# A change to a kernel

A Trainium2 kernel in raw Bass. Each change is traced through the code before it is run; then its result is given, and at the end why.

## The inputs

From the reference program:

~~~python
D_MODEL = 1024
BATCH = 1
SEQ = 512
DEPTH = 2
GLA_HEADS = 4
GLA_DK = 64
GLA_DV = 128
GLA_GATE_RANK = 16
GLA_GATE_TEMP = 16.0
GLA_CHUNK = 64
NSA_HEADS = 8
NSA_KV_GROUPS = 2
NSA_HPG = NSA_HEADS // NSA_KV_GROUPS
NSA_DH = 64
NSA_CMP_BLOCK = 32
NSA_CMP_STRIDE = 16
NSA_CMP_HIDDEN = 128
NSA_SEL_BLOCK = 64
NSA_TOPN = 16
NSA_WINDOW = 512
NSA_QBLOCK = 128
NSA_BRANCHES = 3
SGU_WIDTH = 2 * D_MODEL
SGU_GROUPS = 8
SGU_CHUNK = 128
FFN_HIDDEN = 4 * D_MODEL
NORM_EPS = 1e-6
NEG_BIG = -1e30
POS_BIG = 1e30
EVEN_PROJ_SIZES = (GLA_HEADS * GLA_DK, GLA_HEADS * GLA_DK, GLA_HEADS * GLA_DV, GLA_GATE_RANK, GLA_HEADS * GLA_DV, NSA_HEADS * NSA_DH, NSA_KV_GROUPS * NSA_DH, NSA_KV_GROUPS * NSA_DH, NSA_KV_GROUPS * NSA_DH, NSA_KV_GROUPS * NSA_DH, NSA_KV_GROUPS * NSA_DH, NSA_KV_GROUPS * NSA_DH, NSA_HEADS * NSA_BRANCHES)
EVEN_PROJ_WIDTH = sum(EVEN_PROJ_SIZES)
EVEN_MIX_WIDTH = GLA_HEADS * GLA_DV + NSA_HEADS * NSA_DH
DEPTH_2 = 1
GRID_W = 64
HEAD_DIM = 64
def setup_inputs(seed=0):
    out = dict(first_inputs(seed))
    for name, value in second_inputs(seed + 1).items():
        if name != "x":
            out[name + "_2"] = value
    return out
def setup_inputs(seed=0):
    import zlib
    import numpy as np
    out = dict(_drawn_inputs(seed))
    spreads = {}
    factors = {'nsa_gate_b': 4.689,
     'o_ln_g': 3.8,
     'o_ln_b': 22.564,
     'ln0_b_2': 2.8,
     'b_in_2': 8.0,
     'na_rpb_2': 42.814,
     'swa_sink_2': 64.0,
     'b_out_2': 3.355,
     'ln1_b_2': 2.782,
     'b_ff1_2': 6.871,
     'b_ff2_2': 3.332,
     'ln2_b_2': 2.795}
    for name, (base, spread) in spreads.items():
        noise = np.random.default_rng([zlib.crc32(name.encode()), seed]).standard_normal(out[name].shape)
        drawn = base * np.exp(spread * noise) if base else spread * noise
        out[name] = jnp.asarray(drawn.astype(out[name].dtype))
    for name, factor in factors.items():
        out[name] = (out[name] * factor).astype(out[name].dtype)
    return out
~~~

## The kernel

This version passes the check below. Parts that the changes do not touch are left out, as marked.

~~~python
from contextlib import ExitStack
import numpy as np
import concourse.bass as bass
from concourse import mybir
F32 = mybir.dt.float32
F32R = mybir.dt.float32r
BF16 = mybir.dt.bfloat16
ACT = mybir.ActivationFunctionType
ALU = mybir.AluOpType
AX = mybir.AxisListType
P = 128
T = 512
TB = T // P
D = 1024
KC = D // P
FF = 4 * D
RING = 4
AHEAD = 3
NEG = -1e30
# ... lines 20 to 29 stand in the diff
for _name, _n in STAGES:
    BASE[_name] = NP
# ... lines 32 to 38 left out
CON, NC = {}, 0
# ... lines 40 to 43 left out
ITEM, NI = {}, 0
for _name, _n in [("prep0", 8), ("gla", 4), ("nsa", 4), ("sgu", 16), ("ln0", 8), ("na", 4), ("swa", 4), ("mixed", 8), ("ln1", 8)]:
    ITEM[_name] = NI
    NI += _n
UNITS = []
# ... lines 49 to 53 left out
U_NA = len(UNITS)
# ... lines 55 to 68 left out
def panel_reader(n):
    for name, first, count in [(s, BASE[s], c) for s, c in STAGES]:
        if first <= n < first + count:
            i = n - first
            if name.startswith("ffn"):
                return "act" if i % 16 < 8 else "dve"
            if name == "sgu_in":
# ... lines 76 to 82 stand in the diff
    _r = panel_reader(_n)
    for _e in READS:
        READS[_e].append(READS[_e][-1] + (_r == _e))
# ... lines 86 to 93 stand in the diff
        sems = {}
        def sem(name):
            if name not in sems:
                sems[name] = ctx.enter_context(nc.semaphore(name))
            return sems[name]
        place = [16512]
# ... lines 100 to 107 left out
        raw = keep("raw", [P, RING, KC * P])
        ring = keep("ring", [P, RING, 2, KC * P], F32R)
# ... lines 110 to 115 stand in the diff
        vecs = keep("vecs", [P, NV])
        cons = keep("cons", [P, NC])
# ... lines 118 to 120 left out
        stat = keep("stat", [P, 16, 16])
# ... lines 122 to 124 left out
        def at(name, shape, kb, dt=F32):
            assert shared + int(kb * 1024) + int(np.prod(shape[1:])) * 4 <= nc.sbuf_usable_end, name
            return nc.alloc_sbuf_tensor_at(name, shape, dt, offset=shared + int(kb * 1024))
        xb = at("xb", [P, KC, 2, T], 0, F32R)
        acc = at("acc", [P, KC, T], 32)
# ... lines 130 to 140 left out
        g_r = at("g_r", [P, 4, T], 64)
        n_q = at("n_q", [P, 4, T], 16)
# ... lines 143 to 153 stand in the diff
        c_w2 = at("c_w2", [P, 2, HD], 78.75)
        c_pos = at("c_pos", [P, 2, CMP_BLOCK], 79.25)
        g_wg = at("g_wg", [16, 2 * P], 80)
        n_gate = at("n_gate", [P, TB, 24], 79.5)
        n_p = at("n_p", [P, 2, T], 48)
        n_pt = at("n_pt", [P, 2, T], 52)
        n_o = at("n_o", [P, TB, 8, HD], 56)
# ... lines 161 to 181 left out
        ps = [ctx.enter_context(nc.psum_tensor(f"ps{i}", [P, T], F32)) for i in range(8)]
        ident = cons[:, CON["ident"]:CON["ident"] + P]
# ... lines 184 to 189 left out
        hi_done, lo_done = sem("hi_done"), sem("lo_done")
        panel_done = sem("panel_done")
        taken = {"act": sem("act_taken"), "dve": sem("dve_taken")}
        setup = sem("setup")
        def act_split(act, n, more=0, panels_more=0):
            m = n + AHEAD
            if m >= NP:
                return
            act.wait_ge(landed[m % RING], 16 * (m // RING + 1) + more)
            if m >= RING:
                act.wait_ge(panel_done, m - RING + 1 + panels_more)
            nc.scalar.activation(ring[:, m % RING, 0], raw[:, m % RING], ACT.Copy).then_inc(hi_done, 1)
        def dve_split(dve, n, more=0):
            m = n + AHEAD
            if m >= NP:
                return
            dve.wait_ge(hi_done, m + 1 + more)
# ... lines 207 to 216 stand in the diff
                pe_free(pe, n, free_more)
            pe.wait_ge(lo_done, n + 1 + more)
            bank = ps[BANK[n]] if bank is None else bank
            blocks = list(blocks)
            for i, k in enumerate(blocks):
                if ready is not None:
                    pe.wait_ge(ready[0], ready[1] + k + 1)
                for w, xx in ((0, 0), (0, 1), (1, 0)):
                    mm = nc.tensor.matmul(bank[:, :], ring[:, n % RING, w, k * P:(k + 1) * P], operand[:, k, xx],
                                          start=(i == 0 and w == 0 and xx == 0),
                                          stop=(i == len(blocks) - 1 and w == 1))
            if last:
                mm.then_inc(panel_done, 1)
# ... lines 230 to 237 left out
            act.wait_ge(sem("xf_ready"), i + 1)
# ... lines 239 to 241 left out
            nc.gpsimd.tensor_tensor(dst[:, 1], src, dst[:, 0].bitcast(F32), ALU.subtract).then_inc(sem("xlo_ready"), 1)
        def xf_free(dve, i):
            if i >= 4:
                dve.wait_ge(sem("xlo_ready"), i - 3)
        def item_ready(name):
            return (sem("xlo_ready"), ITEM[name])
        def act_square(act, i, k, src):
            if 8 * i + k >= 2:
                act.wait_ge(sem("sq_summed"), 8 * i + k - 1)
            nc.scalar.activation(sq[:, k % 2], src, ACT.Square).then_inc(sem("sq_ready"), 1)
        def act_squares(act, i, src, wait=None):
# ... lines 253 to 257 left out
        def act_sd(act, i, eps, src=None):
# ... lines 259 to 268 left out
        def pe_square(pe, i, k):
            pe.wait_ge(sem("sq_ready"), 8 * i + k + 1)
            pe_sum(pe, sq[:, k % 2], k).then_inc(sem("sq_summed"), 1)
# ... lines 272 to 282 left out
            mm.then_inc(sem("spread"), 1)
# ... lines 284 to 287 left out
            dve.wait_ge(sem("spread"), SPREAD[name] + 1)
# ... lines 289 to 301 left out
            dve.wait_ge(sem("spread"), SPREAD[name] + 1)
# ... lines 303 to 308 left out
                    .then_inc(sem("xf_ready"), 1)
# ... lines 310 to 347 left out
        def act_items(act, name, dst, src, n=KC, first=0):
            for k in range(n):
                act_item(act, ITEM[name] + k, dst[:, first + k], src(ITEM[name] + k))
        def pool_items(pool, name, dst, src, n=KC, first=0):
# ... lines 352 to 367 left out
        def dve_ln(dve, chain, m, name, g, src=h):
# ... lines 369 to 371 left out
            dve.wait_ge(sem("spread"), SPREAD[f"mean{m}"] + 1)
# ... lines 373 to 382 left out
                                               op0=ALU.mult, op1=ALU.mult).then_inc(sem("xf_ready"), 1)
# ... lines 384 to 386 left out
                act.wait_ge(sem("xf_ready"), i + 1)
# ... lines 388 to 513 left out
                pe.wait_ge(sem("at_out"), u_)
# ... lines 515 to 530 left out
        def pe_attention(pe, first, last, probs, turned, beside=None):
            for i in range(first, last + 2):
                if i < last:
                    pe_scores(pe, i)
                if beside is not None:
                    beside(i - first)
                if first <= i - 1 < last:
                    pe_turn(pe, i - 1, probs)
                if i - 2 >= first:
                    pe_values(pe, i - 2, turned)
        NMAX, SUM, SINK, DEN, REC, WGT = range(6)
        def act_attention(act, first, last, probs, turned, beside=None):
            for i in range(first, last + 2):
                if i < last:
                    kind, g, p, t, k0, nk, head = UNITS[i]
                    s = i % 4
                    act.wait_ge(sem("at_max"), i + 1)
                    if i >= 2:
                        act.wait_ge(sem("at_turn"), i - 1)
                    src = a_s[:, i % 2, 0:nk] if kind == "na" else ps[4 + i % 2][:, 0:nk]
                    nc.scalar.activation(probs[:, i % 2, 0:nk], src, ACT.Exp, bias=stat[:, NMAX, s:s + 1],
                                         accum_out=stat[:, SUM, s:s + 1]).then_inc(sem("at_probs"), 1)
                    if kind == "swa":
                        nc.scalar.activation(stat[:, SINK, s:s + 1], col("sink", head), ACT.Exp,
                                             bias=stat[:, NMAX, s:s + 1]).then_inc(sem("at_sink"), 1)
                if first <= i - 1 < last:
                    nk = UNITS[i - 1][5]
                    act.wait_ge(sem("at_turn"), i)
                    if i >= 3:
                        act.wait_ge(sem("at_values"), i - 2)
                    nc.scalar.activation(turned[:, (i - 1) % 2, 0:nk], ps[6 + (i - 1) % 2][:, 0:nk], ACT.Copy)\
                        .then_inc(sem("at_turned"), 1)
                if beside is not None:
                    beside(i - first)
        def dve_attention(dve, chain, first, last, o, beside=None):
            for i in range(first, last + 2):
# ... lines 567 to 587 left out
                if i - 2 >= first:
                    w = i - 2
                    kind, g, p, t, k0, nk, head = UNITS[w]
                    s = w % 4
                    dve.wait_ge(sem("at_values"), w + 1)
                    den = stat[:, SUM, s:s + 1]
                    if kind == "swa":
                        dve.wait_ge(sem("at_sink"), w - U_SWA + 1)
                        chain(nc.vector.tensor_tensor(stat[:, DEN, s:s + 1], den, stat[:, SINK, s:s + 1], ALU.add))
                        den = stat[:, DEN, s:s + 1]
                    chain(nc.vector.reciprocal(stat[:, REC, s:s + 1], den))
                    res = ps[2][:, 0:HD]
                    dst = o[:, t, head]
# ... lines 601 to 608 stand in the diff
                        nc.vector.tensor_scalar(dst, res, stat[:, REC, s:s + 1], None, ALU.mult)\
                            .then_inc(sem("at_out"), 1)
                if beside is not None:
                    beside(i - first)
        def pe_outs(pe, o, count, wait):
            pe.wait_ge(*wait)
            for k in range(4):
                i = count + k
                if i >= 2:
                    pe.wait_ge(sem("xf_out"), i - 1)
                for t in range(TB):
                    mm = nc.tensor.transpose(ps[4 + i % 2][:, t * P:(t + 1) * P], o[:, t, k * P:(k + 1) * P], ident)
                mm.then_inc(sem("outs_turned"), 1)
        def dve_outs(dve, name, count, scale=None):
            for k in range(4):
                i = ITEM[name] + k
                xf_free(dve, i)
                dve.wait_ge(sem("outs_turned"), count + k + 1)
                bank = ps[4 + (count + k) % 2][:, :]
                if scale is None:
                    ins = nc.vector.tensor_copy(xf[:, i % 4], bank)
# ... lines 630 to 632 left out
                ins.then_inc(sem("xf_ready"), 1)
                dve.wait_ge(sem("xf_ready"), i + 1)
                dve.sem_inc(sem("xf_out"), 1)
# ... lines 636 to 650 left out
                pe.wait_ge(sem("v_done"), v - 1)
# ... lines 652 to 658 left out
                .then_inc(sem("v_done"), 1)
        M0, M2 = BASE["mix0_in"], BASE["mix2_in"]
        block = ctx.enter_context(nc.Block())
        @block.sync
        def _(sp):
# ... lines 664 to 669 left out
            def turn(first):
                for s in range(RING):
                    sp.wait_ge(lo_done, first + s - RING + 1)
# ... lines 673 to 676 left out
            for n in range(NP // RING * RING, NP):
                sp.wait_ge(lo_done, n - RING + 1)
                sp.dma_start(raw[:, n % RING], stream[n]).then_inc(landed[n % RING], 16)
# ... lines 680 to 682 left out
            sp.wait_ge(sem("stored"), 16 * KC)
        @block.gpsimd
# ... lines 685 to 708 stand in the diff
            pool.memset(acc[:, :, :], 0.0).then_inc(sem("acc_zero"), 1)
            pool_residual(pool, 1)
            pool.wait_ge(sem("h_ready"), 2 * KC)
            pool.dma_start(gb[:, :, :], ln_gb).then_inc(sem("sgu_in"), 16)
            pool.dma_start(wst[:, :, :], w_s).then_inc(sem("wst_in"), 16)
            pool.dma_start(bs[:, :], b_s).then_inc(sem("sgu_in"), 16)
# ... lines 715 to 717 left out
            for t in range(TB):
                pool.wait_ge(sem("vn_ready"), t + 1)
                if t == 0:
                    pool.wait_ge(sem("sgu_in"), 32)
# ... lines 722 to 758 left out
        def _(pe):
# ... lines 760 to 775 left out
                pe.wait_ge(sem("v_done"), 4)
# ... lines 777 to 799 left out
                        pe.wait_ge(sem("gla_out_taken"), 2 * (t - 2) + odd + 1)
# ... lines 801 to 812 left out
            for i in range(23):
# ... lines 814 to 825 left out
                        gla_increment(c)
# ... lines 827 to 888 stand in the diff
            pe_spread(pe, "post1")
            B = BASE["sgu_in"]
# ... lines 891 to 898 left out
            pe_pair(pe, B, (sem("pre_lo"), KC), lambda k: pe_square(pe, 4, k))
# ... lines 900 to 931 left out
                             (sem("xlo_ready"), ITEM["sgu"] + KC * half) if k == 0 else None)
# ... lines 933 to 936 left out
            pe_ffn(pe, "ffn1", (sem("pre_lo"), 2 * KC), lambda k: pe_square(pe, 6, k), norm=7)
# ... lines 938 to 948 left out
            pe.wait_ge(sem("v_done"), 10)
# ... lines 950 to 965 left out
            pe_outs(pe, a_o[:, :, :, :].rearrange("p t h d -> p t (h d)"), 8, (sem("at_out"), U_SWA))
            pe.wait_ge(sem("xf_out"), 12)
            pe.wait_ge(sem("v_done"), 11)
# ... lines 969 to 973 left out
            pe_outs(pe, w_o[:, :, :, :].rearrange("p t h d -> p t (h d)"), 12, (sem("at_out"), NU))
# ... lines 975 to 994 left out
        def _(act):
# ... lines 996 to 1004 left out
            def copy_out(n, dst, func=ACT.Copy, **kw):
                act.wait_ge(panel_done, n + 1)
                return nc.scalar.activation(dst, ps[BANK[n]][:, :], func, **kw).then_inc(taken["act"], 1)
# ... lines 1008 to 1042 left out
                        .then_inc(sem("gla_out_taken"), 1)
            for i in range(23):
# ... lines 1045 to 1083 left out
                if i == 19:
                    act.wait_ge(sem("gla_ssq"), TB)
# ... lines 1086 to 1112 stand in the diff
            act_ffn(act, "ffn0", norm=3)
            act.wait_ge(sem("corrected"), 1)
# ... lines 1115 to 1118 left out
            for i in range(2 * KC):
                act_split(act, B + i)
                act.wait_ge(taken["dve"], READS["dve"][B + i + 1])
                if i >= 2:
                    act.wait_ge(sem("vt_turn"), i - 1)
                nc.scalar.activation(sq[:, i % 2], xf[:, 2 + i % 2], ACT.Gelu_apprx_tanh).then_inc(sem("v_gelu"), 1)
# ... lines 1125 to 1166 left out
            def beside(i, first, count, take):
                if i < NA_UNITS:
                    for b in blocks_beside(i, count, NA_UNITS):
                        if b % KC == 0:
                            act_split(act, first + b // KC)
                        if b % KC == KC - 1:
                            take(b // KC)
# ... lines 1174 to 1204 left out
                act.wait_ge(sem("xf_ready"), i + 1)
                nc.scalar.activation(h[:, k], tile(i), ACT.Identity, bias=col("ln2_b", k)).then_inc(sem("y_ready"), 1)
        @block.vector
        def _(dve):
# ... lines 1209 to 1257 left out
                dve.wait_ge(sem("gla_out_taken"), 2 * t + 2)
# ... lines 1259 to 1261 left out
            def gla_norm(t):
                v = g_o[:, t].rearrange("p (h d) -> p h d", h=4)
                nc.vector.tensor_tensor(v, v, stat[:, 4, 4 * t:4 * t + 4].unsqueeze(2).to_broadcast([P, 4, P]),
                                        ALU.mult).then_inc(sem("gla_o_ready"), 1)
            for i in range(23):
# ... lines 1267 to 1275 left out
                    for c in range(2 * (i - 12), min(2 * (i - 12) + 2, 2 * TB - 1)):
                        gla_step(c)
# ... lines 1278 to 1283 stand in the diff
                    for t in range(TB):
                        gla_norm(t)
# ... lines 1286 to 1350 stand in the diff
            dve.wait_ge(sem("acc_zero"), 1)
            dve_ffn(dve, "ffn0")
# ... lines 1353 to 1369 left out
                    dve.wait_ge(sem("spread"), SPREAD["pre2"] + 1)
# ... lines 1371 to 1399 left out
            dve.wait_ge(sem("sgu_in"), 32)
# ... lines 1401 to 1409 left out
                nc.vector.tensor_tensor(u[:, k], u[:, k], sq[:, k % 2], ALU.mult).then_inc(sem("xf_ready"), 1)
# ... lines 1411 to 1443 left out
            def beside(i, first, count):
                if i < NA_UNITS:
                    for b in blocks_beside(i, count, NA_UNITS):
                        if b % KC == 0:
                            dve_split(dve, first + b // KC)
# ... lines 1449 to 1481 left out
                    .then_inc(sem("xf_ready"), 1)
# ... lines 1483 to 1485 left out
            for k in range(KC):
                dve_split(dve, B + k)
                dve.wait_ge(panel_done, B + k + 1)
                nc.vector.tensor_tensor(h[:, k], h[:, k], ps[(B + k) % 4][:, :], ALU.add).then_inc(taken["dve"], 1)
            dve_ln(dve, chain, 1, "ln1", "ln1_g")
            for k in range(KC):
                dve.wait_ge(sem("ln_h"), KC + k + 1)
                ins = nc.vector.tensor_scalar(acc[:, k], h[:, k], ALPHA, col("b_ff2", k), ALU.mult, ALU.add)
            chain(ins)
            dve_ffn(dve, "ffn2")
            dve_ln(dve, chain, 2, None, "ln2_g", acc)
def packed(inputs):
    f = {k: np.asarray(v) for k, v in inputs.items()}
    def panels(w, cols=None):
# ... lines 1500 to 1505 stand in the diff
    def ffn(w1, w2):
        parts = []
        for g in range(FF // D):
            parts += [panels(w1[:, g * D:(g + 1) * D]), panels(w2[g * D:(g + 1) * D])]
        return parts
    r = np.arange
    w = f["e_w_in"][0]
    misc = np.concatenate([1024 + r(32), 2832 + r(24), 2728 + r(72)])
    even = np.concatenate([misc, r(0, 1024), r(1040, 1552), paired(1552), r(2064, 2832)])
    w2 = f["w_in_2"][0]
    two = np.concatenate([r(0, 1536), paired(1536), r(2048, 2304)])
    gates = np.concatenate([np.concatenate([2304 + c * P + r(P), 3328 + c * P + r(P)]) for c in range(KC)])
    gp = panels(w2, gates)
# ... lines 1519 to 1525 stand in the diff
        return v.reshape(-1, P).T
    gate_b = np.zeros((P, 1), np.float32)
# ... lines 1528 to 1556 left out
        for half in (0, ROPE_HALF):
            rope[hd + half:hd + half + ROPE_HALF, 0] = np.cos(ang).T
            rope[hd + half:hd + half + ROPE_HALF, 1] = np.sin(ang).T
    pos = np.tile(f["nsa_cmp_pos"][0].transpose(2, 0, 1), (2, 1, 1))
# ... lines 1561 to 1565 left out
        row, cc = divmod(p, NA_W)
# ... lines 1567 to 1590 left out
~~~

## The check

Each version is built for the chip and then run in the instruction-level simulator with its race detector on. The run must end, and the outputs must be finite and agree with the reference within bounds. A version can fail by a data race, a semaphore race, a deadlock, NaN or inf, wrong values, a read of memory that it has not written, or a refusal by the build. The simulator fills memory that was never written with NaN and refuses most reads of bytes that still belong to an earlier tile. The race detector takes semaphore waits and drains, with what follows from them, as order. Queue order serves between TensorE's matmuls and transposes, except in the row-tile case below; on another engine it does not order a compute instruction's write after an earlier compute instruction's read, whatever the distance. It also counts as data races, when nothing orders them, two engines on one PSUM bank and 32-partition quadrant, reads included; two matmuls from different row tiles of one tiling mode into one bank and quadrant; and two Pool instructions in which different Q7 cores both read or both write the same 16 partitions, the cores being counted from each operand's start partition. A wait on an engine's compute instruction covers its earlier compute instructions. Most reads of SBUF or PSUM bytes last written under another tensor's name are refused, padding included.

## Change 1, to the kernel above

~~~diff
--- before.py
+++ after.py
@@ -20,10 +20,12 @@
 HD = 64
 GLA_CHUNK = 64
 CMP_BLOCK, CMP_STRIDE, N_CMP = 32, 16, 31
+CMP_STEP = 8
+CMP_STEPS = 2 * CMP_BLOCK // CMP_STEP
 NA_W, NA_ROWS, NA_KW = 64, 8, 16
 ROPE_HALF = 8
 ALPHA = float(2.0 ** 0.25)
-STAGES = [("mix0_in", 23), ("mix0_out", 8), ("ffn0", 64), ("sgu_in", 32), ("sgu_out", 16), ("ffn1", 64),
+STAGES = [("mix0_in", 23), ("mix0_gla", 4), ("mix0_nsa", 4), ("ffn0", 64), ("sgu_in", 32), ("sgu_out", 16), ("ffn1", 64),
           ("mix2_in", 18), ("mix2_gate", 16), ("mix2_branch", 8),
           ("mix2_out", 8), ("ffn2", 64)]
 BASE, NP = {}, 0
@@ -76,7 +78,7 @@
                 return "dve"
             if name == "sgu_out":
                 return "act" if i < 8 else "dve"
-            return "dve" if name in ("mix2_branch", "mix2_out") else "act"
+            return "dve" if name in ("mix0_nsa", "mix2_branch", "mix2_out") else "act"
     raise AssertionError(n)
 READS = {"act": [0], "dve": [0]}
 for _n in range(NP):
@@ -86,8 +88,15 @@
 NA_UNITS = U_SWA - U_NA
 BESIDE = set(range(BASE["mix2_in"] + 12, BASE["mix2_branch"]))
 BANK = [n % 2 if n in BESIDE else n % 4 for n in range(NP)]
+BANKS = [{b} for b in BANK]
+for _j in range(4):
+    BANKS[BASE["mix0_gla"] + _j] = {0, 1}
+    BANKS[BASE["mix0_nsa"] + _j] = {2 * (_j % 2), 2 * (_j % 2) + 1}
 def blocks_beside(i, count, units):
     return range(i * count * KC // units, (i + 1) * count * KC // units)
+CMP_AT = {"blocks": 0, "hidden": 2, "gelu": 31, "turn": 33, "copy": 34, "kv": 35, "kv_copy": 36}
+SCORE_AT = (38, 45)
+OUT_AT = (52, 55, 58)
 NA_END = [next(i for i in range(NA_UNITS) if KC * c + KC - 1 in blocks_beside(i, 6, NA_UNITS)) for c in range(6)]
 def build(nc, stream, x, vec, con, rope, cmp_pos, cmp_w1, cmp_w2, gate_w, ln_gb, w_s, b_s, rpb, out, stop=None):
     with ExitStack() as ctx:
@@ -110,6 +119,7 @@
         xf_at = place[0]
         xf = keep("xf", [P, 4, T])
         sq = keep("sq", [P, 2, T])
+        diag_at = place[0]
         diag = keep("diag", [P, TB, P])
         rs = keep("rs", [P, T])
         misc = keep("misc", [P, T])
@@ -143,11 +153,13 @@
         n_c = at("n_c", [P, 2, T], 72)
         n_k = at("n_k", [P, 2, T], 24)
         n_v = at("n_v", [P, 2, TB, P], 28)
-        c_w1 = [at("c_w1k", [P, CMP_BLOCK, P], 32), at("c_w1v", [P, CMP_BLOCK, P], 48)]
-        c_bl = at("c_bl", [P, 2, CMP_BLOCK, 32], 64)
-        c_s = at("c_s", [P, 2, TB, 4, 32], 32)
-        c_e = at("c_e", [P, 2, TB, 4, 32], 36)
-        c_pt = at("c_pt", [P, 2, TB, P], 40)
+        c_w1 = at("c_w1", [P, 2, CMP_STEP, P], 64)
+        c_bl = nc.alloc_sbuf_tensor_at("c_bl", [P, 2, CMP_STEP, 2 * 32], F32, offset=diag_at)
+        c_hg = at("c_hg", [HD, 2, P], 81)
+        c_s = at("c_s", [P, 2, TB, 4, 32], 64)
+        c_e = at("c_e", [P, 2, TB, 4, 32], 68)
+        c_pt = at("c_pt", [P, 2, TB, P], 72)
+        c_x = at("c_x", [P, 8, HD], 64)
         c_g = at("c_g", [P, 2, 2, 32], 76)
         c_kc = at("c_kc", [P, 32], 76.5)
         c_vbd = at("c_vbd", [P, 2, 4, HD], 76.75)
@@ -207,10 +219,11 @@
             nc.vector.tensor_tensor(ring[:, m % RING, 1], raw[:, m % RING], ring[:, m % RING, 0].bitcast(F32),
                                     ALU.subtract).then_inc(lo_done, 1)
         def pe_free(pe, n, more=0):
-            before = [m for m in range(max(0, n - 8), n) if BANK[m] == BANK[n]]
-            if before:
-                r = panel_reader(before[-1])
-                pe.wait_ge(taken[r], READS[r][before[-1] + 1] + more)
+            for bank in sorted(BANKS[n]):
+                before = [m for m in range(max(0, n - 8), n) if bank in BANKS[m]]
+                if before:
+                    r = panel_reader(before[-1])
+                    pe.wait_ge(taken[r], READS[r][before[-1] + 1] + more)
         def pe_panel(pe, n, operand, ready=None, more=0, free_more=0, blocks=range(KC), bank=None, free=True,
                      last=True):
             if free:
@@ -601,8 +614,13 @@
                     if kind in ("sel", "win"):
                         gate = n_gate[:, t, 3 * head + (1 if kind == "sel" else 2):3 * head + (2 if kind == "sel" else 3)]
                         chain(nc.vector.tensor_tensor(stat[:, WGT, s:s + 1], stat[:, REC, s:s + 1], gate, ALU.mult))
-                        if w >= 1:
-                            dve.wait_ge(sem("at_out"), w)
+                        if kind == "sel":
+                            nc.vector.tensor_scalar(dst, res, stat[:, WGT, s:s + 1], None, ALU.mult)\
+                                .then_inc(sem("at_out"), 1)
+                            if beside is not None:
+                                beside(i - first)
+                            continue
+                        dve.wait_ge(sem("at_out"), w)
                         nc.vector.scalar_tensor_tensor(out=dst, in0=res, scalar=stat[:, WGT, s:s + 1], in1=dst,
                                                        op0=ALU.mult, op1=ALU.add).then_inc(sem("at_out"), 1)
                     else:
@@ -685,24 +703,32 @@
         def _(pool):
             chain = Chain(pool, "pool_chain")
             pool.dma_start(g_wg[:, :], gate_w).then_inc(sem("gate_w_in"), 16)
-            pool.dma_start(c_w2[:, :, :], cmp_w2).then_inc(sem("cmp_in0"), 16)
-            pool.dma_start(c_pos[:, :, :], cmp_pos).then_inc(sem("cmp_in0"), 16)
+            pool.dma_start(c_w2[:, :, :], cmp_w2).then_inc(sem("cmp_in"), 16)
+            pool.dma_start(c_pos[:, :, :], cmp_pos).then_inc(sem("cmp_in"), 16)
             pool.memset(g_at[:, :, :, :], 0.0)
             pool.memset(g_ke[:, :, :, :, :], 0.0).then_inc(sem("gla_zero"), 1)
             pool_items(pool, "prep0", xa, tile)
+            pool.wait_ge(sem("spread"), 1)
+            pool.memset(c_bl[:, :, :, :], 0.0).then_inc(sem("cmp_zero"), 1)
+            pool.memset(c_vbd[:, :, :, :], 0.0).then_inc(sem("cmp_zero"), 1)
             pool.wait_ge(sem("gla_scores_out"), 8)
+            pool.wait_ge(sem("cmp_zero"), 2)
             for r in (0, HD):
                 v = g_at[r:r + HD, :, :, r:r + HD].rearrange("p a t i -> p (a t) i")
                 pool.affine_select(out=v, in_=v, compare_op=ALU.is_ge, fill=0.0, base=0,
                                    pattern=[[0, 4 * TB], [1, HD]], channel_multiplier=-1)\
                     .then_inc(sem("gla_masked"), 1)
-            pool.wait_ge(sem("gla_out_taken"), 2 * TB)
-            pool.dma_start(c_w1[0][:, :, :], cmp_w1[0]).then_inc(sem("cmp_in0"), 16)
-            pool.wait_ge(sem("outs_turned"), 4)
-            pool.dma_start(c_w1[1][:, :, :], cmp_w1[1]).then_inc(sem("cmp_in1"), 16)
+            pool.wait_ge(sem("xf_ready"), ITEM["gla"] + 4)
+            def load_w1(q):
+                i, first = divmod(q * CMP_STEP, CMP_BLOCK)
+                pool.dma_start(c_w1[:, q % 2], cmp_w1[i][:, first:first + CMP_STEP])\
+                    .then_inc(sem(f"cmp_w1_in{q % 2}"), 16)
+            load_w1(0)
+            load_w1(1)
             pool_items(pool, "gla", xb, tile, 4)
-            pool.memset(c_g[:, :, :, :], 0.0).then_inc(sem("cmp_zero"), 1)
-            pool.memset(c_vbd[:, :, :, :], 0.0).then_inc(sem("cmp_zero"), 1)
+            for q in range(2, CMP_STEPS):
+                pool.wait_ge(sem("cmp_hidden"), q - 1)
+                load_w1(q)
             pool_items(pool, "nsa", xb, tile, 4, 4)
             pool_residual(pool, 0)
             pool.wait_ge(sem("h_ready"), KC)
@@ -827,62 +853,115 @@
                 if i in (16, 17):
                     gla_output(2 * (i - 16))
                     gla_output(2 * (i - 16) + 1)
+                if i == 19:
+                    pe.wait_ge(sem("gla_out_taken"), 2 * TB)
+                    for t in range(TB):
+                        mm = nc.tensor.transpose(ps[4][:, t * P:(t + 1) * P], misc[:, t * P:(t + 1) * P], ident)
+                    mm.then_inc(sem("gates_turned"), 1)
+            pe.wait_ge(sem("gates_out"), 1)
             pe.wait_ge(sem("gla_out_taken"), 2 * TB)
             pe_value(pe, 20)
             pe_outs(pe, g_o, 0, (sem("gla_o_ready"), TB))
             pe_value(pe, 22)
-            pe.wait_ge(sem("xf_out"), 4)
-            for i in range(2):
-                pe.wait_ge(sem(f"cmp_in{i}"), 16 if i else 48)
-                pe.wait_ge(sem("cmp_blocks"), i + 1)
+            def gla_out_block(b):
+                n, k = BASE["mix0_gla"] + b // KC, b % KC
+                if k == 0:
+                    pe_free(pe, n)
+                    pe.wait_ge(lo_done, n + 1)
+                    if b == 0:
+                        pe.wait_ge(sem("xlo_ready"), ITEM["gla"] + 4)
+                for w, xx in ((0, 0), (0, 1), (1, 0)):
+                    mm = nc.tensor.matmul(ps[k // 4][:, :], ring[:, n % RING, w, k * P:(k + 1) * P],
+                                          xb[:, k % 4, xx], start=(k % 4 == 0 and w == 0 and xx == 0),
+                                          stop=(k % 4 == 3 and w == 1))
+                if k == KC - 1:
+                    mm.then_inc(panel_done, 1)
+            def cmp_hidden(q):
+                pe.wait_ge(sem("cmp_blocks"), q + 1)
+                pe.wait_ge(sem(f"cmp_w1_in{q % 2}"), 16 * (q // 2 + 1))
+                i, first = divmod(q * CMP_STEP, CMP_BLOCK)
+                for pos in range(CMP_STEP):
+                    mm = nc.tensor.matmul(ps[3][0:HD, i * P:(i + 1) * P], c_bl[:, q % 2, pos], c_w1[:, q % 2, pos],
+                                          start=(first + pos == 0), stop=(first + pos == CMP_BLOCK - 1))
+                mm.then_inc(sem("cmp_hidden"), 1)
+            def cmp_turn():
+                pe.wait_ge(sem("cmp_gelu"), 1)
+                for i in range(2):
+                    mm = nc.tensor.transpose(ps[3][:, i * HD:(i + 1) * HD], c_hg[:, i], ident[0:HD, 0:HD])
+                mm.then_inc(sem("cmp_turned"), 1)
+            def cmp_kv():
+                pe.wait_ge(sem("cmp_copied"), 1)
                 for g in range(2):
-                    for pos in range(CMP_BLOCK):
-                        mm = nc.tensor.matmul(ps[2 * i + g][:, 0:N_CMP], c_w1[i][HD * g:HD * g + HD, pos],
-                                              c_bl[HD * g:HD * g + HD, i, pos, 0:N_CMP], start=(pos == 0),
-                                              stop=(pos == CMP_BLOCK - 1))
-                    mm.then_inc(sem("cmp_hidden"), 1)
-            pe.wait_ge(sem("cmp_gelu"), 4)
-            for g in range(2):
-                mm = nc.tensor.matmul(ps[4][HD * g:HD * g + HD, 0:32], c_w2[:, 0], c_g[:, 0, g], start=True, stop=True)
-            mm.then_inc(sem("cmp_kv"), 1)
-            for g in range(2):
-                for j in range(4):
-                    mm = nc.tensor.matmul(ps[5][32 * j:32 * j + 32, g * HD:(g + 1) * HD], c_g[:, 1, g], c_w2[:, 1],
-                                          start=True, stop=True)
-            mm.then_inc(sem("cmp_kv"), 1)
-            pe.wait_ge(sem("cmp_kv_ready"), 2)
-            for g in range(2):
+                    mm = nc.tensor.matmul(ps[3][HD * g:HD * g + HD, 0:32], c_w2[:, 0], c_g[:, 0, g], start=True,
+                                          stop=True)
+                for g in range(2):
+                    for j in range(4):
+                        mm = nc.tensor.matmul(ps[3][32 * j:32 * j + 32, P + g * HD:P + (g + 1) * HD], c_g[:, 1, g],
+                                              c_w2[:, 1], start=True, stop=True)
+                mm.then_inc(sem("cmp_kv"), 1)
+            def cmp_score(g):
+                if g == 0:
+                    pe.wait_ge(sem("cmp_kv_ready"), 1)
+                else:
+                    pe.wait_ge(sem("cmp_probs_turned"), 1)
                 r = slice(HD * g, HD * g + HD)
                 for t in range(TB):
                     for j in range(4):
-                        mm = nc.tensor.matmul(ps[6 + g][:, (4 * t + j) * 32:(4 * t + j + 1) * 32],
+                        mm = nc.tensor.matmul(ps[3][:, (4 * t + j) * 32:(4 * t + j + 1) * 32],
                                               n_q[r, j, t * P:(t + 1) * P], c_kc[r, :], start=True, stop=True)
                 mm.then_inc(sem("cmp_scores"), 1)
-            for t in range(TB):
-                mm = nc.tensor.transpose(ps[t % 2][:, t * P:(t + 1) * P], misc[:, t * P:(t + 1) * P], ident)
-            mm.then_inc(sem("gates_turned"), 1)
-            for g in range(2):
+            def cmp_turn_probs(g):
                 pe.wait_ge(sem("cmp_probs"), g + 1)
                 for t in range(TB):
-                    mm = nc.tensor.transpose(ps[2 + g][:, t * P:(t + 1) * P],
+                    mm = nc.tensor.transpose(ps[3][:, t * P:(t + 1) * P],
                                              c_e[:, g, t].rearrange("p h c -> p (h c)"), ident)
-                mm.then_inc(sem("cmp_turn"), 1)
-            for g in range(2):
-                pe.wait_ge(sem("cmp_turned"), g + 1)
-                for t in range(TB):
-                    i = 4 * g + t
-                    if i >= 2:
-                        pe.wait_ge(sem("cmp_out_taken"), i - 1)
-                    nc.tensor.matmul(ps[4 + i % 2][:, 0:256], c_pt[:, g, t],
-                                     c_vbd[:, g].rearrange("p h d -> p (h d)"), start=True, stop=True)\
-                        .then_inc(sem("cmp_out"), 1)
-            pe.wait_ge(sem("cmp_out_taken"), 8)
-            pe_attention(pe, 0, U_NA, n_p, n_pt)
-            pe_outs(pe, n_o[:, :, :, :].rearrange("p t h d -> p t (h d)"), 4, (sem("at_out"), U_NA))
-            for k in range(KC):
-                pe_panel(pe, BASE["mix0_out"] + k, xb, item_ready("gla") if k == 0 else None)
-                if k >= 1:
-                    pe_square(pe, 1, k - 1)
+                mm.then_inc(sem("cmp_probs_turn"), 1)
+            def cmp_output(t):
+                pe.wait_ge(sem("cmp_probs_turned"), 2)
+                if t >= 1:
+                    pe.wait_ge(sem("cmp_out_taken"), t)
+                for g in range(2):
+                    mm = nc.tensor.matmul(ps[3][:, 256 * g:256 * g + 256], c_pt[:, g, t],
+                                          c_vbd[:, g].rearrange("p h d -> p (h d)"), start=True, stop=True)
+                mm.then_inc(sem("cmp_out"), 1)
+            def beside_nsa(i):
+                if i % 2 == 0 and i < U_NA:
+                    gla_out_block(i // 2)
+                q, part = divmod(i - CMP_AT["hidden"], 4)
+                if part == 0 and 0 <= q < CMP_STEPS:
+                    cmp_hidden(q)
+                if i == CMP_AT["turn"]:
+                    cmp_turn()
+                if i == CMP_AT["kv"]:
+                    cmp_kv()
+                for g in range(2):
+                    if i == SCORE_AT[g]:
+                        cmp_score(g)
+                    if i == SCORE_AT[g] + 4:
+                        cmp_turn_probs(g)
+                if i in OUT_AT:
+                    cmp_output(OUT_AT.index(i))
+            pe.wait_ge(sem("xf_out"), 4)
+            pe.wait_ge(sem("v_done"), 6)
+            pe_attention(pe, 0, U_NA, n_p, n_pt, beside_nsa)
+            cmp_output(TB - 1)
+            pe_outs(pe, n_o[:, :, :, :].rearrange("p t h d -> p t (h d)"), 4, (sem("cmp_added"), TB))
+            for j in range(4):
+                n = BASE["mix0_nsa"] + j
+                pe_free(pe, n)
+                pe.wait_ge(lo_done, n + 1)
+                for k in range(KC):
+                    if j == 0 and k < 4:
+                        pe.wait_ge(sem("xlo_ready"), ITEM["nsa"] + k + 1)
+                    for w, xx in ((0, 0), (0, 1), (1, 0)):
+                        mm = nc.tensor.matmul(ps[2 * (j % 2) + k // 4][:, :], ring[:, n % RING, w, k * P:(k + 1) * P],
+                                              xb[:, 4 + k % 4, xx], start=(k % 4 == 0 and w == 0 and xx == 0),
+                                              stop=(k % 4 == 3 and w == 1))
+                mm.then_inc(panel_done, 1)
+                if j >= 1:
+                    pe_square(pe, 1, 2 * j - 2)
+                    pe_square(pe, 1, 2 * j - 1)
+            pe_square(pe, 1, KC - 2)
             pe_square(pe, 1, KC - 1)
             pe_spread(pe, "post0")
             pe_ffn(pe, "ffn0", (sem("pre_lo"), 0), lambda k: pe_square(pe, 2, k), norm=3)
@@ -1086,27 +1165,38 @@
                     nc.scalar.activation(stat[:, 1, 0:16], stat[:, 0, 0:16], ACT.Sqrt, scale=1.0 / P,
                                          bias=con_col("eps6")).then_inc(sem("gla_sd"), 1)
             act_items(act, "gla", xb, tile, 4)
-            act.wait_ge(sem("cmp_zero"), 2)
-            for i in range(2):
+            def beside_nsa(i):
+                j, part = divmod(i, 16)
+                n = BASE["mix0_gla"] + j
+                if part == 0 and j < 4:
+                    act_split(act, n)
+                if part == 15:
+                    act.wait_ge(panel_done, n + 1)
+                    nc.scalar.activation(acc[:, 2 * j], ps[0][:, :], ACT.Copy)
+                    nc.scalar.activation(acc[:, 2 * j + 1], ps[1][:, :], ACT.Copy).then_inc(taken["act"], 1)
+                if i == CMP_AT["gelu"]:
+                    act.wait_ge(sem("cmp_hidden"), CMP_STEPS)
+                    nc.scalar.activation(c_hg[:, :, :], ps[3][0:HD, 0:2 * P].rearrange("p (i d) -> p i d", i=2),
+                                         ACT.Gelu_apprx_tanh).then_inc(sem("cmp_gelu"), 1)
                 for g in range(2):
-                    act.wait_ge(sem("cmp_hidden"), 2 * i + g + 1)
-                    nc.scalar.activation(c_g[:, i, g, 0:N_CMP], ps[2 * i + g][:, 0:N_CMP], ACT.Gelu_apprx_tanh)\
-                        .then_inc(sem("cmp_gelu"), 1)
-            for g in range(2):
-                act.wait_ge(sem("cmp_centred"), g + 1)
-                nc.scalar.activation(c_e[:, g], c_s[:, g], ACT.Exp).then_inc(sem("cmp_exp"), 1)
-            for g in range(2):
-                act.wait_ge(sem("cmp_turn"), g + 1)
-                nc.scalar.activation(c_pt[:, g], ps[2 + g][:, :].rearrange("p (t q) -> p t q", t=TB), ACT.Copy)\
-                    .then_inc(sem("cmp_turned"), 1)
-            act_attention(act, 0, U_NA, n_p, n_pt)
+                    if i == SCORE_AT[g] + 2:
+                        act.wait_ge(sem("cmp_centred"), g + 1)
+                        nc.scalar.activation(c_e[:, g], c_s[:, g], ACT.Exp).then_inc(sem("cmp_exp"), 1)
+                    if i == SCORE_AT[g] + 5:
+                        act.wait_ge(sem("cmp_probs_turn"), g + 1)
+                        nc.scalar.activation(c_pt[:, g], ps[3][:, :].rearrange("p (t q) -> p t q", t=TB), ACT.Copy)\
+                            .then_inc(sem("cmp_probs_turned"), 1)
+            act_attention(act, 0, U_NA, n_p, n_pt, beside_nsa)
             act_items(act, "nsa", xb, tile, 4, 4)
-            for k in range(KC):
-                n = BASE["mix0_out"] + k
-                act_split(act, n)
-                act.wait_ge(panel_done, n + 1)
-                act_square(act, 1, k, ps[BANK[n]][:, :])
-                copy_out(n, acc[:, k])
+            def act_squares_pair(j):
+                act.wait_ge(taken["dve"], READS["dve"][BASE["mix0_nsa"] + j + 1])
+                act_square(act, 1, 2 * j, acc[:, 2 * j])
+                act_square(act, 1, 2 * j + 1, acc[:, 2 * j + 1])
+            for j in range(4):
+                act_split(act, BASE["mix0_nsa"] + j)
+                if j >= 1:
+                    act_squares_pair(j - 1)
+            act_squares_pair(3)
             act_sd(act, 1, "eps6")
             act_between(act, 0, 0, 2, 2)
             act_sd(act, 2, "eps6")
@@ -1278,6 +1368,12 @@
                 if i in (17, 18):
                     gla_squares(2 * (i - 17))
                     gla_squares(2 * (i - 17) + 1)
+                if i == 19:
+                    dve.wait_ge(sem("gates_turned"), 1)
+                    for t in range(TB):
+                        ins = nc.vector.tensor_copy(n_gate[:, t], ps[4][:, t * P + 32:t * P + 56])
+                    chain(ins)
+                    dve.sem_inc(sem("gates_out"), 1)
                 if i == 20:
                     dve.wait_ge(sem("gla_sd"), 1)
                     chain(nc.vector.reciprocal(stat[:, 4, 0:16], stat[:, 1, 0:16]))
@@ -1286,65 +1382,97 @@
             dve_value(dve, 20, n_v[:, 0])
             dve_outs(dve, "gla", 0, lambda k: (col("gla_norm", k), g_r[:, k]))
             dve_value(dve, 22, n_v[:, 1])
-            dve.wait_ge(sem("cmp_in0"), 48)
-            for i in range(2):
+            def cmp_blocks(q):
+                if q == 0:
+                    dve.wait_ge(sem("cmp_zero"), 2)
+                    dve.wait_ge(sem("cmp_in"), 32)
+                    dve.wait_ge(taken["act"], READS["act"][M0 + 23])
+                if q >= 2:
+                    dve.wait_ge(sem("cmp_hidden"), q - 1)
+                i, first = divmod(q * CMP_STEP, CMP_BLOCK)
+                half, at_s = divmod(first, CMP_STRIDE)
                 src = n_c[:, i].rearrange("p (c s) -> p s c", s=CMP_STRIDE)
-                for half in range(2):
-                    sl = slice(CMP_STRIDE * half, CMP_STRIDE * half + CMP_STRIDE)
-                    ins = nc.vector.tensor_tensor(c_bl[:, i, sl, 0:N_CMP], src[:, :, half:half + N_CMP],
-                                                  c_pos[:, i, sl].unsqueeze(2).to_broadcast([P, CMP_STRIDE, N_CMP]),
-                                                  ALU.add)
+                for g in range(2):
+                    r = slice(HD * g, HD * g + HD)
+                    ins = nc.vector.tensor_tensor(c_bl[r, q % 2, :, 32 * g:32 * g + N_CMP],
+                                                  src[r, at_s:at_s + CMP_STEP, half:half + N_CMP],
+                                                  c_pos[r, i, first:first + CMP_STEP].unsqueeze(2)
+                                                  .to_broadcast([HD, CMP_STEP, N_CMP]), ALU.add)
                 ins.then_inc(sem("cmp_blocks"), 1)
-            dve.wait_ge(sem("cmp_kv"), 1)
-            nc.vector.tensor_copy(c_kc[:, :], ps[4][:, 0:32]).then_inc(sem("cmp_kv_ready"), 1)
-            dve.wait_ge(sem("cmp_kv"), 2)
-            for j in range(4):
-                r = slice(32 * j, 32 * j + 32)
-                ins = nc.vector.tensor_copy(c_vbd[r, :, j], ps[5][r, 0:2 * HD].rearrange("p (g d) -> p g d", g=2))
-            ins.then_inc(sem("cmp_kv_ready"), 1)
-            for g in range(2):
+            def cmp_copy():
+                dve.wait_ge(sem("cmp_turned"), 1)
+                nc.vector.tensor_copy(c_g[:, :, :, :].rearrange("p i g c -> p (i g c)"), ps[3][:, 0:2 * HD])\
+                    .then_inc(sem("cmp_copied"), 1)
+            def cmp_kv_copy():
+                dve.wait_ge(sem("cmp_kv"), 1)
+                nc.vector.tensor_copy(c_kc[:, :], ps[3][:, 0:32])
+                for j in range(4):
+                    r = slice(32 * j, 32 * j + 32)
+                    ins = nc.vector.tensor_copy(c_vbd[r, :, j], ps[3][r, P:2 * P].rearrange("p (g d) -> p g d", g=2))
+                ins.then_inc(sem("cmp_kv_ready"), 1)
+            def cmp_centre(g):
                 dve.wait_ge(sem("cmp_scores"), g + 1)
                 for t in range(TB):
                     neg = cons[:, CON["cmpneg"] + 32 * t:CON["cmpneg"] + 32 * t + 32].unsqueeze(1)
-                    ins = nc.vector.tensor_tensor(c_s[:, g, t], ps[6 + g][:, t * P:(t + 1) * P]
+                    ins = nc.vector.tensor_tensor(c_s[:, g, t], ps[3][:, t * P:(t + 1) * P]
                                                   .rearrange("p (h c) -> p h c", h=4), neg.to_broadcast([P, 4, 32]),
                                                   ALU.add)
                 chain(ins)
                 flat = c_s[:, g].rearrange("p t h c -> p (t h) c")
-                chain(nc.vector.tensor_reduce(stat[:, g, 0:16], flat, AX.X, ALU.max))
-                nc.vector.tensor_tensor(flat, flat, stat[:, g, 0:16].unsqueeze(2).to_broadcast([P, 16, 32]),
+                chain(nc.vector.tensor_reduce(stat[:, 7, 0:16], flat, AX.X, ALU.max))
+                nc.vector.tensor_tensor(flat, flat, stat[:, 7, 0:16].unsqueeze(2).to_broadcast([P, 16, 32]),
                                         ALU.subtract).then_inc(sem("cmp_centred"), 1)
-            dve.wait_ge(sem("gates_turned"), 1)
-            for t in range(TB):
-                ins = nc.vector.tensor_copy(n_gate[:, t], ps[t % 2][:, t * P + 32:t * P + 56])
-            chain(ins)
-            for g in range(2):
+            def cmp_normalise(g):
                 dve.wait_ge(sem("cmp_exp"), g + 1)
                 for t in range(TB):
                     one = cons[:, CON["cmpone"] + 32 * t:CON["cmpone"] + 32 * t + 32].unsqueeze(1)
                     ins = nc.vector.tensor_tensor(c_e[:, g, t], c_e[:, g, t], one.to_broadcast([P, 4, 32]), ALU.mult)
                 chain(ins)
                 flat = c_e[:, g].rearrange("p t h c -> p (t h) c")
-                chain(nc.vector.tensor_reduce(stat[:, 2 + g, 0:16], flat, AX.X, ALU.add))
-                chain(nc.vector.tensor_scalar(stat[:, 4 + g, 0:16], stat[:, 2 + g, 0:16], 1e-30, None, ALU.max))
-                chain(nc.vector.reciprocal(stat[:, 6 + g, 0:16] if g == 0 else stat[:, 9, 0:16],
-                                           stat[:, 4 + g, 0:16]))
-                rec = stat[:, 6, 0:16] if g == 0 else stat[:, 9, 0:16]
+                den, kept, rec = (stat[:, row, 0:16] for row in (7, 9, 10))
+                chain(nc.vector.tensor_reduce(den, flat, AX.X, ALU.add))
+                chain(nc.vector.tensor_scalar(kept, den, 1e-30, None, ALU.max))
+                chain(nc.vector.reciprocal(rec, kept))
                 nc.vector.tensor_tensor(flat, flat, rec.unsqueeze(2).to_broadcast([P, 16, 32]), ALU.mult)\
                     .then_inc(sem("cmp_probs"), 1)
-            for g in range(2):
-                for t in range(TB):
-                    i = 4 * g + t
-                    dve.wait_ge(sem("cmp_out"), i + 1)
-                    gate = n_gate[:, t, 12 * g:12 * g + 12:3].unsqueeze(2).to_broadcast([P, 4, HD])
-                    nc.vector.tensor_tensor(n_o[:, t, 4 * g:4 * g + 4],
-                                            ps[4 + i % 2][:, 0:256].rearrange("p (h d) -> p h d", h=4), gate,
-                                            ALU.mult).then_inc(sem("cmp_out_taken"), 1)
-            dve.wait_ge(sem("cmp_out_taken"), 8)
-            dve_attention(dve, chain, 0, U_NA, n_o)
+            def cmp_add(t):
+                dve.wait_ge(sem("cmp_out"), t + 1)
+                dve.wait_ge(sem("at_out"), 16 * (t + 1))
+                if t >= 1:
+                    dve.wait_ge(sem("cmp_added"), t)
+                gate = n_gate[:, t, 0:24:3].unsqueeze(2).to_broadcast([P, 8, HD])
+                nc.vector.tensor_tensor(c_x[:, :, :], ps[3][:, :].rearrange("p (h d) -> p h d", h=8), gate,
+                                        ALU.mult).then_inc(sem("cmp_out_taken"), 1)
+                dve.wait_ge(sem("cmp_out_taken"), t + 1)
+                nc.vector.tensor_tensor(n_o[:, t], n_o[:, t], c_x[:, :, :], ALU.add).then_inc(sem("cmp_added"), 1)
+            def beside_nsa(i):
+                j, part = divmod(i, 16)
+                if part == 0 and j < 4:
+                    dve_split(dve, BASE["mix0_gla"] + j)
+                q, part = divmod(i - CMP_AT["blocks"], 4)
+                if part == 0 and 0 <= q < CMP_STEPS:
+                    cmp_blocks(q)
+                if i == CMP_AT["copy"]:
+                    cmp_copy()
+                if i == CMP_AT["kv_copy"]:
+                    cmp_kv_copy()
+                for g in range(2):
+                    if i == SCORE_AT[g] + 1:
+                        cmp_centre(g)
+                    if i == SCORE_AT[g] + 3:
+                        cmp_normalise(g)
+                if i - 1 in OUT_AT:
+                    cmp_add(OUT_AT.index(i - 1))
+            dve_attention(dve, chain, 0, U_NA, n_o, beside_nsa)
+            cmp_add(TB - 1)
             dve_outs(dve, "nsa", 4)
-            for k in range(KC):
-                dve_split(dve, BASE["mix0_out"] + k)
+            for j in range(4):
+                n = BASE["mix0_nsa"] + j
+                dve_split(dve, n)
+                dve.wait_ge(panel_done, n + 1)
+                for k in (2 * j, 2 * j + 1):
+                    ins = nc.vector.tensor_tensor(acc[:, k], acc[:, k], ps[2 * (j % 2) + k % 2][:, :], ALU.add)
+                ins.then_inc(taken["dve"], 1)
             dve_rms(dve, chain, 1, "post0")
             dve_between(dve, 1, 0, 2)
             dve_deferred(dve, chain, 2)
@@ -1500,6 +1628,8 @@
         w = w if cols is None else w[:, cols]
         n = w.shape[1] // P
         return w.reshape(KC, P, n, P).transpose(2, 1, 0, 3).reshape(n, P, KC * P)
+    def halves(w):
+        return w.reshape(4, P, 4, 2, P).transpose(2, 1, 3, 0, 4).reshape(4, P, KC * P)
     def paired(first):
         hd = np.arange(8 * HD).reshape(2, 4, HD).transpose(1, 0, 2).reshape(-1)
         return first + hd
@@ -1519,7 +1649,7 @@
     branch = panels(np.concatenate([f["w_branch_na_2"][0], f["w_branch_swa_2"][0]], 0))
     ow = f["o_w_out"][0]
     stream = np.concatenate(
-        [panels(w, even), panels(f["e_w_out"][0]), *ffn(f["ffn_w1"][0], f["ffn_w2"][0]), panels(f["o_w_in"][0], np.concatenate([2 * D + r(2 * D), r(2 * D)])),
+        [panels(w, even), halves(f["e_w_out"][0][:512]), halves(f["e_w_out"][0][512:]), *ffn(f["ffn_w1"][0], f["ffn_w2"][0]), panels(f["o_w_in"][0], np.concatenate([2 * D + r(2 * D), r(2 * D)])),
          panels(ow[:D]), panels(ow[D:]), *ffn(f["ffn_w1"][1], f["ffn_w2"][1]), panels(w2, two), gp, branch,
          panels(f["w_out_2"][0]), *ffn(f["w_ff1_2"][0], f["w_ff2_2"][0])])
     def cols(v):
~~~

### Trace

1. The diff, hunk by hunk.
- Constants: `CMP_STEP = 8`, `CMP_STEPS = 8`; `mix0_out` becomes `mix0_gla` and `mix0_nsa`, 4 panels each; `mix0_nsa` is read by "dve".
- `BANKS` sets for `pe_free`; schedules `CMP_AT`, `SCORE_AT`, `OUT_AT`.
- SBUF: `c_bl` at `diag_at`; `c_w1`, `c_s`, `c_x` at 64 KiB, `c_e` at 68, `c_pt` at 72, `c_hg` at 81.
- `dve_attention`: "sel" units now overwrite `n_o`.
- Pool: memsets of `c_bl`, `c_vbd`; `load_w1` into two slots.
- PE, ACT, DVE: gate transposes into `ps[4]` at i == 19; the compressed branch moves into `beside_nsa` on `ps[3]`; GLA projection in `ps[0]`, `ps[1]`; NSA projection added into `acc`.
- `packed`: `halves`.

2. Space and aliases. `c_bl` is 2·8·64·4 = 4096 bytes, `diag` 8192. `c_hg` needs 1 KiB, 81 to 82, above `g_wg` at 80 to 81; the limit is left out. `c_w1` (64 to 72) lies on `g_r`. Does the load come too early? `pool.wait_ge(sem("xf_ready"), ITEM["gla"] + 4)` is 12, raised by the last `dve_outs` item, the reader of `g_r`. Closed. `c_pt` (72 to 76) overwrites `n_c`, after `cmp_probs_turn`, which follows `cmp_hidden` 8 and so all `cmp_blocks` reads. The later write of `diag` is left out.

3. Is `beside_nsa` reached for all i? `cmp_add` waits `at_out` up to 16·4 = 64, the panels take i // 2 = 0..31 blocks, so `U_NA` = 64 fits, and i runs 0..65. The early `continue` in the "sel" branch calls `beside` itself once. The order of `UNITS` is left out, so "sel" before "win" and t-major order cannot be checked.

4. Hidden layer. DVE runs `cmp_blocks(q)` at i = 4q, PE `cmp_hidden(q)` at 4q + 2. q = 0: i_ = 0, first 0, half 0, at_s 0. q = 2: first 16, half 1, at_s 0, waiting `cmp_hidden` ≥ 1, which frees slot 0. q = 7: first 24, half 1, at_s 8, waits 6. Pool waits the same q − 1 before `load_w1(q)`; PE waits `cmp_w1_in{q % 2}` ≥ 16·(q // 2 + 1), with one DMA in flight per semaphore. Both SBUF inputs of `cmp_blocks` start at `r`. The off-diagonal blocks and column 31 are zero from the memset, awaited by `cmp_zero` 2. The group for i_ = 1 starts at q = 4, after group 0 ended at q = 3, so the cleared bits cost nothing. Columns 31 and 63 of `c_g` become gelu(0) = 0, which replaces the removed memset.

5. Can Pool block the chain? `load_w1(2)` comes after `pool_items("gla")`, which PE's first `gla_out_block` needs (`xlo_ready` 12); neither depends on `cmp_hidden`. No cycle there.

6. Owners of `ps[3]`, in order.
- ACT gelu at i = 31 waits `cmp_hidden` 8 (PE i = 30).
- `cmp_turn` (33) waits `cmp_gelu`; `cmp_copy` (34) waits `cmp_turned`; `cmp_kv` (35) waits `cmp_copied`; `cmp_kv_copy` (36) waits `cmp_kv`.
- `cmp_score(0)` (38) waits `cmp_kv_ready`, on the last copy, covering `c_kc`.
- `cmp_centre` (39), exp (40), `cmp_normalise` (41), `cmp_turn_probs` (42) via `cmp_probs`, ACT copy (43).
- `cmp_score(1)` (45) waits `cmp_probs_turned` 1; the same chain to 50. Its row tile 64 is thereby ordered after row tile 0.
- `cmp_output(t)` waits `cmp_probs_turned` 2 and `cmp_out_taken` ≥ t.

Every handover has a wait. One doubt: `cmp_turn` has 64 rows, `cmp_hidden` and `cmp_kv` 128, but semaphores lie between them.

7. `stat` row 7 is reused. `cmp_centre(0)` reads it in the subtract that raises `cmp_centred`; `cmp_normalise(0)` writes it after `cmp_exp` 1, which follows that. `cmp_centre(1)` writes row 7 after `cmp_scores` 2, downstream of `cmp_probs` 1. Rows 9 and 10 close by the same chain. The NSA attention stays within rows 0 to 5. `c_x` (64 to 66) overwrites `c_s[:, 0]`, whose exp precedes `cmp_out`; reuse is closed by `cmp_added` ≥ t.

8. Does `cmp_add` deadlock on DVE's own `at_out`? At i = 53 unit 51 is done, count 52 ≥ 16; i = 56 gives 55 ≥ 32; i = 59 gives 58 ≥ 48; the last follows the loop with 64. Is the "sel" write of `n_o` (56 to 64 KiB) ordered after old GLA readers? Its `at_values` wait descends from PE's `xf_out` 4.

9. Projection banks. Panel 23 starts at i = 0, ends at block 7, i = 14; ACT copies at i = 15 and raises `taken["act"]`. Panel 24 at i = 16: `pe_free` finds 23 for banks 0 and 1. For 23 it finds panels 20 and 21; `v_done` 6 covers the value stage. ACT copies at 15, 31, 47, 63. `act_split(23 + j)` fills ring panel 26 + j, waiting `panel_done` ≥ 23 + j, already met at i = 16j. Panel 27 (banks 0, 1) waits on 26's copy. Panel 28 (banks 2, 3) finds 22 for bank 2 and nothing for bank 3 in 20..27; attention and `cmp_add` reads are covered by `pe_outs` waiting `cmp_added` 4, after `at_out` 64. Panels 29, 30 wait on DVE's adds. DVE's add into `acc[k]` follows ACT's copy through panel 27's `pe_free`. FFN panel 31, bank 3, finds 30.

10. `acc` spans 32 to 48 KiB; `n_p` starts at 48 and `n_v` ends at 32. ACT writes `acc` at i ≥ 15, after GLA has been consumed. `halves` yields index (j, p, half, kblock, c), matching k // 4 as the bank and k % 4 as the contraction block; output block 2j + half matches both readers.

11. Gates at i == 19. PE waits `gla_out_taken` 8, transposes into `ps[4]`, DVE copies columns 32 to 56, `gates_out` precedes `pe_outs`. Earlier users of `ps[4]` and the gate sigmoid are left out. `n_gate` (79.5 to 79.875) clears `g_wg`.

12. Pool neighbours. The `c_vbd` memset and `affine_select` are separated by `cmp_zero` 2. The memsets cover all 128 partitions, like the items before. `c_vbd` at 76.75 is written after `spread` 1; other tensors at that offset are left out. After the last `affine_select` come only DMAs, then `pool_items`, whose waits are left out; the removed `gla_out_taken` and `outs_turned` waits are replaced by `xf_ready` 12, which follows `outs_turned` 4 and so the masked scores.

13. No fault follows from the printed lines. The riskiest new access is panel 28 writing bank 3 with no `pe_free` wait, closed by `pe.wait_ge(*wait)` in `pe_outs` on `cmp_added` ≥ 4. The open points include the unit order, `diag` reuse and the space limit, all in omitted lines. The forecast is a pass.

Verdict before the run: it passes the check (chance of passing: 66 in 100).

### Result

The version passed the check.

## Why change 1 passed

A near version failed with a data race:

~~~text
PsumBankConflict: PSUM bank conflict (core 0): DVE READ(ps3) and the earlier PE WRITE(ps3) both use PSUM bank 3, partitions 0-31, and nothing orders them: the earlier instruction is PE instruction #1260 and engine DVE is only synchronized with PE instructions through #1254.
Prior Instruction I-2142 :  PE Matmult out=[dt.float32@ps3_set+256:[[512, 128], [1, 256]]] in=[dt.float32@c_vbd_93_set+256:[[512, 128], [1, 256]], dt.float32@c_pt_89_set+512:[[1024, 128], [1, 128]]] start_tensor_calc=True stop_tensor_calc=True tile_size=(128, 128) tile_position=(0, 0)  update:S[cmp_out]++1
[cut]
~~~

From that version to this one:

~~~diff
--- before.py
+++ after.py
@@ -97,5 +97,5 @@
 CMP_AT = {"blocks": 0, "hidden": 2, "gelu": 31, "turn": 33, "copy": 34, "kv": 35, "kv_copy": 36}
 SCORE_AT = (38, 45)
-OUT_AT = [52 + 2 * i for i in range(6)]
+OUT_AT = (52, 55, 58)
 NA_END = [next(i for i in range(NA_UNITS) if KC * c + KC - 1 in blocks_beside(i, 6, NA_UNITS)) for c in range(6)]
 def build(nc, stream, x, vec, con, rope, cmp_pos, cmp_w1, cmp_w2, gate_w, ln_gb, w_s, b_s, rpb, out, stop=None):
@@ -160,5 +160,5 @@
         c_e = at("c_e", [P, 2, TB, 4, 32], 68)
         c_pt = at("c_pt", [P, 2, TB, P], 72)
-        c_x = at("c_x", [P, 2, 4, HD], 64)
+        c_x = at("c_x", [P, 8, HD], 64)
         c_g = at("c_g", [P, 2, 2, 32], 76)
         c_kc = at("c_kc", [P, 32], 76.5)
@@ -917,13 +917,12 @@
                                              c_e[:, g, t].rearrange("p h c -> p (h c)"), ident)
                 mm.then_inc(sem("cmp_probs_turn"), 1)
-            def cmp_output(i):
-                t, g = divmod(i, 2)
-                if i == 0:
-                    pe.wait_ge(sem("cmp_probs_turned"), 2)
-                if i >= 2:
-                    pe.wait_ge(sem("cmp_out_taken"), i - 1)
-                nc.tensor.matmul(ps[3][:, 256 * g:256 * g + 256], c_pt[:, g, t],
-                                 c_vbd[:, g].rearrange("p h d -> p (h d)"), start=True, stop=True)\
-                    .then_inc(sem("cmp_out"), 1)
+            def cmp_output(t):
+                pe.wait_ge(sem("cmp_probs_turned"), 2)
+                if t >= 1:
+                    pe.wait_ge(sem("cmp_out_taken"), t)
+                for g in range(2):
+                    mm = nc.tensor.matmul(ps[3][:, 256 * g:256 * g + 256], c_pt[:, g, t],
+                                          c_vbd[:, g].rearrange("p h d -> p (h d)"), start=True, stop=True)
+                mm.then_inc(sem("cmp_out"), 1)
             def beside_nsa(i):
                 if i % 2 == 0 and i < U_NA:
@@ -946,7 +945,6 @@
             pe.wait_ge(sem("v_done"), 6)
             pe_attention(pe, 0, U_NA, n_p, n_pt, beside_nsa)
-            cmp_output(6)
-            cmp_output(7)
-            pe_outs(pe, n_o[:, :, :, :].rearrange("p t h d -> p t (h d)"), 4, (sem("cmp_added"), 8))
+            cmp_output(TB - 1)
+            pe_outs(pe, n_o[:, :, :, :].rearrange("p t h d -> p t (h d)"), 4, (sem("cmp_added"), TB))
             for j in range(4):
                 n = BASE["mix0_nsa"] + j
@@ -1438,16 +1436,14 @@
                 nc.vector.tensor_tensor(flat, flat, rec.unsqueeze(2).to_broadcast([P, 16, 32]), ALU.mult)\
                     .then_inc(sem("cmp_probs"), 1)
-            def cmp_add(i):
-                t, g = divmod(i, 2)
-                dve.wait_ge(sem("cmp_out"), i + 1)
+            def cmp_add(t):
+                dve.wait_ge(sem("cmp_out"), t + 1)
                 dve.wait_ge(sem("at_out"), 16 * (t + 1))
-                if i >= 2:
-                    dve.wait_ge(sem("cmp_added"), i - 1)
-                gate = n_gate[:, t, 12 * g:12 * g + 12:3].unsqueeze(2).to_broadcast([P, 4, HD])
-                nc.vector.tensor_tensor(c_x[:, g], ps[3][:, 256 * g:256 * g + 256].rearrange("p (h d) -> p h d", h=4),
-                                        gate, ALU.mult).then_inc(sem("cmp_out_taken"), 1)
-                dve.wait_ge(sem("cmp_out_taken"), i + 1)
-                dst = n_o[:, t, 4 * g:4 * g + 4]
-                nc.vector.tensor_tensor(dst, dst, c_x[:, g], ALU.add).then_inc(sem("cmp_added"), 1)
+                if t >= 1:
+                    dve.wait_ge(sem("cmp_added"), t)
+                gate = n_gate[:, t, 0:24:3].unsqueeze(2).to_broadcast([P, 8, HD])
+                nc.vector.tensor_tensor(c_x[:, :, :], ps[3][:, :].rearrange("p (h d) -> p h d", h=8), gate,
+                                        ALU.mult).then_inc(sem("cmp_out_taken"), 1)
+                dve.wait_ge(sem("cmp_out_taken"), t + 1)
+                nc.vector.tensor_tensor(n_o[:, t], n_o[:, t], c_x[:, :, :], ALU.add).then_inc(sem("cmp_added"), 1)
             def beside_nsa(i):
                 j, part = divmod(i, 16)
@@ -1469,6 +1465,5 @@
                     cmp_add(OUT_AT.index(i - 1))
             dve_attention(dve, chain, 0, U_NA, n_o, beside_nsa)
-            cmp_add(6)
-            cmp_add(7)
+            cmp_add(TB - 1)
             dve_outs(dve, "nsa", 4)
             for j in range(4):
~~~

The exposed place is `ps[3]`, which the whole compressed branch now shares between PE, ACT and DVE. The deciding rule is in the Trainium skill, page "PSUM — Partial Sum Buffer": two engines on one bank and 32-partition quadrant collide even on disjoint columns, so the guard goes by bank, not address. The message applies the same rule.

The near version treated `ps[3][:, 256 * g:256 * g + 256]` as two buffers. `cmp_output(1)` had no wait, and of the `cmp_out` counts `cmp_add(0)` waited only for 1. The message shows a PE write at `ps3_set+256` raising `cmp_out` (g = 1, #1260), with DVE synchronized only through #1254; its operand `c_pt_89_set+512` is `c_pt[:, 1, 0]`, so the write is `cmp_output(1)`. The reader's line is cut from the message, but the code leaves only `cmp_add(0)` on columns 0 to 255: DVE's earlier reads of `ps[3]` precede `cmp_probs_turned` 2, and every later `cmp_add` waits for `cmp_out` ≥ 2.

Here both matmuls sit in one `cmp_output(t)`, with `mm.then_inc(sem("cmp_out"), 1)` on the second; matmuls complete in program order. `dve.wait_ge(sem("cmp_out"), t + 1)` therefore covers both writes, and `pe.wait_ge(sem("cmp_out_taken"), t)` holds the next pair until the one whole-bank read has completed: t = 1 waits for 1, t = 3 for 3. `c_x` became one `[P, 8, HD]` buffer, its reuse guarded by `cmp_added` ≥ t. On a chip the near version risks a collision error and wrong reads (not run); the simulator pass settles nothing about the chip.

The trace in hindsight. Step 6 came closest, listing handovers of `ps[3]`, including `cmp_out_taken` ≥ t, but not `cmp_add`'s wait on `cmp_out`; step 13 ranked panel 28 as riskiest instead. Step 2 is false in giving `diag` 8192 bytes: `[P, TB, P]` in fp32 is 4·128·4 = 2048 bytes per partition, so the 4096 bytes of `c_bl` run 2048 bytes past `diag`, and `rs` is the tensor declared next; the trace never checked that overlap. In step 12, "like the items before" rests on unprinted operands. Steps 2, 3, 10, 11 and 12 rested on left-out lines (space limit, later `diag` write, `U_NA` = 64 and unit order, GLA's last readers, earlier `ps[4]` users, `pool_items` waits). The pass settles these for the simulator.

To carry over. When a change moves several PE outputs into one PSUM bank and quadrant, check that each write either waits for the reader of the previous write to that bank, not to that column range, or comes before that reader and is covered by the reader's own wait; halves of a bank on the same partitions are not a double buffer.
